# A change to a kernel

A Trainium2 kernel in raw Bass. Each change is traced through the code before it is run; then its result is given, and at the end why.

## The inputs

From the reference program:

~~~python
D_MODEL = 1024
BATCH = 1
SEQ = 256
DEPTH = 2
HEAD_DIM = 64
N_HEADS = D_MODEL // HEAD_DIM
D_FF = 4 * D_MODEL
DECAY_LORA = 64
AAA_LORA = 64
GATE_LORA = 160
N_SHIFT_MIX = 6
BLOCK_Q = 128
N_A_LAYERS = DEPTH // 2
N_B_LAYERS = DEPTH - N_A_LAYERS
NORM_EPS = 1e-6
GN_EPS = 64e-5
N_MIXERS = 2
NEG = -1e30
D_FF_2 = 4 * D_MODEL
RET_HEADS = 4
RET_DK = D_MODEL // RET_HEADS
RET_DV = 2 * RET_DK
RET_CHUNK = 128
RET_THETA = 10000.0
RET_IN = 2 * RET_HEADS * RET_DK + 2 * RET_HEADS * RET_DV
MOBA_HEADS = 8
MOBA_DH = D_MODEL // MOBA_HEADS
MOBA_BLOCK = 256
MOBA_TOPK = 3
MOBA_QCHUNK = 8
ROPE_THETA = 500000.0
ROPE_DIM = MOBA_DH // 4
MOBA_IN = 3 * MOBA_HEADS * MOBA_DH
_drawn_inputs = setup_inputs
def setup_inputs(seed=0):
    out = dict(first_inputs(seed))
    for name, value in second_inputs(seed + 1).items():
        if name != "x":
            out[name + "_2"] = value
    return out
def setup_inputs(seed=0):
    import zlib
    import numpy as np
    out = dict(_drawn_inputs(seed))
    spreads = {}
    factors = {'rwkv_w1': 8.0,
     'rwkv_w2': 8.0,
     'rwkv_a0': 2.977,
     'rwkv_a1': 3.052,
     'rwkv_a2': 3.171,
     'rwkv_k_k': 4.025,
     'rwkv_lnx_w': 2.787,
     'rwkv_lnx_b': 5.155,
     'kv_norm_g': 2.99,
     'k_norm_g': 5.84,
     'attn_norm_g': 5.918,
     'q_norm_g': 6.089,
     'ln_mlp_post_1_2': 2.787,
     'ln_mix_post_1_2': 2.904}
    for name, (base, spread) in spreads.items():
        noise = np.random.default_rng([zlib.crc32(name.encode()), seed]).standard_normal(out[name].shape)
        drawn = base * np.exp(spread * noise) if base else spread * noise
        out[name] = __import__('jax').numpy.asarray(drawn.astype(out[name].dtype))
    for name, factor in factors.items():
        out[name] = (out[name] * factor).astype(out[name].dtype)
    return out
~~~

## The kernel

This version passes the check below. Parts that the changes do not touch are left out, as marked.

~~~python
from contextlib import ExitStack
import numpy as np
import concourse.bass as bass
from concourse import mybir
F32 = mybir.dt.float32
F32R = mybir.dt.float32r
ACT = mybir.ActivationFunctionType
ALU = mybir.AluOpType
AXX = mybir.AxisListType.X
P = 128
D = 1024
T = 256
FF = 4096
MT = T // P
KT = D // P
RAW_RING, SPLIT_RING = 4, 2
UK, UN = 4, 512
# ... lines 18 to 83 left out
def constants():
# ... lines 85 to 99 left out
    h = np.arange(D) // HD
# ... lines 101 to 121 left out
def build(nc, a, out):
    with ExitStack() as ctx:
# ... lines 124 to 127 left out
        X = sb("X", [P, MT, D])
# ... lines 129 to 152 left out
        def gain(name, k):
            i = VECS.index(name)
# ... lines 155 to 160 left out
        post_ss = small[:, 8:12].rearrange("p (m n) -> p m n", m=2)
        post_ms, post_sd, post_rstd = small[:, 12:14], small[:, 14:16], small[:, 16:18]
        eps_col = small[:, 22:23]
        norm_v, norm_w = small[:, 24:26], small[:, 26:28]
# ... lines 165 to 168 left out
        XN, JUNK = at(4096, MT, D), at(6144, 2, UN)
# ... lines 170 to 178 left out
        w2s, a2s, g2a, g2b = at(10496, D), at(11520, D), at(12544, D), at(13568, D)
        QUARTER = GATE - P
        rT, kT, V, G = at(14592, KT, T), at(16640, KT, T), at(18688, MT, D), at(20736, MT, D)
# ... lines 182 to 190 left out
        Y = at(0, MT, D)
# ... lines 192 to 197 left out
        W = at(9264, D)
# ... lines 199 to 208 left out
        fK, fKP, fV, fQ = at(0, KT, T), at(8240, NH, T), at(12336, MT, D), at(14384, KT, T)
# ... lines 210 to 214 left out
        fO, fCAUSAL = at(22192, MT, D), at(7200, 384)
        rDEC, rCOS, rSIN = at(0, RET_H, T), at(1024, T), at(1280, T)
        rQ, rK = at(1536, RET_H, 2, T), at(7168, RET_H, 2, T)
        rV, rG = at(9216, MT, 2 * D), at(13312, MT, 2 * D)
# ... lines 219 to 221 left out
        POST = at(20224, 2, D)
# ... lines 223 to 225 left out
        mK, mV = at(7168, KT, T), at(9216, MT, D)
        mL, mE, mPT = at(11264, 2, 384), at(12032, 2, 384), at(12800, 2, 384)
        mO = at(13568, MT, D)
        raw_landed = [sem(f"raw_landed{i}") for i in range(RAW_RING)]
        hi_done, lo_done, unit_used = sem("hi_done"), sem("lo_done"), sem("unit_used")
# ... lines 231 to 241 left out
        row_ready, half_done = sem("row_ready"), sem("half_done")
        first_columns = sem("first_columns")
        differences, rate_weighted = sem("differences"), sem("rate_weighted")
        pss_done, pms_done, psd_done, ptmp_done = (sem(n) for n in (
            "pss_done", "pms_done", "psd_done", "ptmp_done"))
# ... lines 247 to 337 left out
        def _(act):
            done = [0]
            def hi_unit(u):
                act.wait_ge(raw_landed[u % RAW_RING], raw_full(u))
                for e in range(2):
                    ks = slice(e * UK // 2, (e + 1) * UK // 2)
                    if u >= SPLIT_RING:
                        act.wait_ge(unit_used, 2 * (u - SPLIT_RING) + e + 1)
# ... lines 346 to 364 left out
            def root(name):
                act.wait_ge(ms_done, ROOTS[name] + 1)
                act.activation(norm_sd, norm_v, ACT.Sqrt).then_inc(sd_done, 1)
            def norm_first():
# ... lines 369 to 371 left out
                act.activation(XM[0][:, 4:6].rearrange("p k t -> p (k t)"), X[:, 1, UN:D], ACT.Square,
# ... lines 373 to 375 left out
                for f in range(2):
                    s = slice(f * UN, (f + 1) * UN)
                    act.activation(XN[:, 1, s], X[:, 1, s], ACT.Copy, scale=norm_rstd[:, 1:2]).then_inc(xn_act, 1)
            def fetch(func, i=0):
                act.activation(small[:, i:i + 1], eps_col, func)
            def turn_hi(name, banks=None):
                i = TI[name]
                _, g, kt, _, half = TURNS[i]
                for b in banks or range(kt // 2):
                    act.wait_ge(turned, TURNED0[i] + b + 1)
                    if name == "attn":
                        act.wait_ge(turned_lo, SPLIT0[TI["kv"]] + b + 1)
                    src = bank_kt(turn_bank(name, b))
                    if g is None:
                        x = turn_slot(name, b)
                        act.activation(XH[:, x:x + 2], src, ACT.Copy).then_inc(turned_hi, 1)
                        continue
                    for j in range(2):
                        k = 2 * b + j
                        ins = act.activation(XH[:, half * KT + k], src[:, j], ACT.Copy, scale=gain(g, k))
                    ins.then_inc(turned_hi, 1)
            def read_chunk(name, n, put, ahead=False):
                g, kt = CHUNK0[name] + n, dict((q[0], q[1]) for q in GEMMS)[name]
                ue = U0[name] + (n + 1) * kt // UK
                hi_upto(ue + 1)
                act.wait_ge(unit_used, 2 * (ue))
                if ahead:
                    hi_upto(ue + 2)
                for j in range(2):
                    put(n, j, psum[(g % 2) * 2 + j]).then_inc(acc_read["act"], 1)
            def by_feature(dst):
                return lambda n, j, b: act.activation(
                    dst[:, 4 * n + 2 * j:4 * n + 2 * j + 2], b[:, :].rearrange("p (a t) -> p a t", a=2), ACT.Copy)
            def squared_and_scaled(dst, g):
                def put(n, j, b):
                    k = 4 * n + 2 * j
                    ins = act.activation(fSQ[:, k:k + 2], b[:, :].rearrange("p (a t) -> p a t", a=2), ACT.Square)
                    if n == 1 and j == 1:
                        ins.then_inc(sq_ready, 1)
                    for e in range(2):
                        ins = act.activation(dst[:, k + e], b[:, e * T:(e + 1) * T], ACT.Copy, scale=gain(g, k + e))
                    return ins
                return put
            def by_token_plain(dst):
                return lambda n, j, b: act.activation(dst[:, j, n * UN:(n + 1) * UN], b[:, :], ACT.Copy)
            def by_token(dst, func=ACT.Copy):
                return lambda n, j, b: act.activation(dst[:, j, n * UN:(n + 1) * UN], b[:, :], func,
                                                      scale=norm_rstd[:, j:j + 1])
            def mlp(i, after):
                b, name, t0 = U0[f"mlp{i}"], f"mlp{i}", 4 * MLP_STEPS * i
                def low_half(t):
                    if t % 4 < 3:
                        act.wait_ge(up_done, (t0 + t) // 4 * 3 + t % 4 + 1)
                    else:
                        act.wait_ge(unit_used, 2 * (b + (t - 3 if t > 3 else 2)))
                    if t0 + t >= 4:
                        act.wait_ge(up_sum, t0 + t - 3)
                    act.activation(UPL[:, t % 4], psum[up_bank(t)][:, T:2 * T], ACT.Copy).then_inc(up_low, 1)
                def hidden_hi(t):
                    act.wait_ge(square_done, t0 + t + 1)
                    act.activation(XH[:, KT + t % 8], HID[:, t % 4], ACT.Copy).then_inc(h_hi, 1)
                hi_upto(b + 2)
                for j in range(MLP_STEPS):
                    ua = b + (4 * j - 2 if j else 0)
                    hi_upto(ua + 3)
                    low_half(4 * j)
                    low_half(4 * j + 1)
                    low_half(4 * j + 2)
                    hi_upto(ua + 4)
                    low_half(4 * j + 3)
                    if 1 <= j <= 4:
                        square(name, j - 1)
                    hidden_hi(4 * j)
                    hidden_hi(4 * j + 1)
                    hidden_hi(4 * j + 2)
                    hidden_hi(4 * j + 3)
                    if j:
                        hi_upto(ua + 6)
                hi_upto(b + MLP_UNITS)
                if after:
                    hi_upto(b + MLP_UNITS + 1)
                    turn_hi(after, (0, 1))
                    hi_upto(b + MLP_UNITS + 2)
            def post_norm(i, u_of, bank0):
                order = squares_order(i)
                hi_upto(u_of(0) + 1)
                for q, (n, m) in enumerate(order):
                    if (q == 2 if i == 0 else q == 0) and i < 3:
                        hi_upto(u_of(1))
                        hi_upto(u_of(1) + 1)
                    if m == 0 and n:
# ... lines 467 to 482 stand in the diff
                act.wait_ge(sums_ms, i + 1)
                r = rn if i == 0 else frn
                act.activation(r, r, ACT.Sqrt).then_inc(sums_sd, 1)
            def head_exp(a0, h, L, E):
                act.wait_ge(maxed, a0 + h + 1)
                if h >= 2:
                    act.wait_ge(e_turned, a0 + h - 1)
                for m in range(MT):
                    c0, c1 = (0, P) if m == 0 else (P, 3 * P)
                    ins = act.activation(E[:, h % 2, c0:c1], L[:, h % 2, c0:c1], ACT.Exp,
                                         bias=att_nmax[:, h % 4, m:m + 1],
                                         accum_out=att_sum[:, h % 16, m:m + 1])
                ins.then_inc(expd, 1)
            def attention(a0, heads, L, E, PT, ring, name):
                for h in range(1, heads + 1):
                    if h < heads:
                        head_exp(a0, h, L, E)
                    if h >= 1:
                        g = h - 1
                        act.wait_ge(e_turned, a0 + g + 1)
                        if g >= ring:
                            act.wait_ge(av_prod, a0 + g - ring + 1)
                        act.activation(PT[:, g % ring], psum[2 + g % 2][:, 0:384], ACT.Copy).then_inc(pt_ready, 1)
            act.wait_ge(eps_ready, 1)
            fetch(ACT.Sqrt)
            norm_first()
            act.wait_ge(vecs_in, 16)
            def first_turned(b):
                act.wait_ge(turned, b + 1)
                for j in range(2):
                    k = 2 * b + j
                    ins = act.activation(hT[:, k], bank_kt(4 + b)[:, j], ACT.Copy, scale=gain("rwkv_norm_g", k))
                ins.then_inc(hT_ready, 1)
            def first_to_hi(b):
                act.wait_ge(first_mixed, b + 1)
                act.activation(XH[:, 2 * b:2 * b + 2], XM[0][:, 2 * b:2 * b + 2], ACT.Copy).then_inc(first_hi, 1)
            first_turned(0)
            hi_upto(1)
            first_to_hi(0)
            for b in range(1, 4):
                first_turned(b)
            hi_upto(2)
            for b in range(1, 4):
                first_to_hi(b)
            def mix_to_hi(order, half):
                act.wait_ge(mixed, order)
                act.activation(XH[:, half * KT:(half + 1) * KT], XM[order % 2], ACT.Copy).then_inc(mix_hi, 1)
            hi_upto(3)
            act.wait_ge(differences, 4)
            for k in range(KT):
                ins = act.activation(XA[:, k], xxT[:, k], ACT.Copy, scale=gain("mu4", k))
            ins.then_inc(rate_weighted, 1)
            read_chunk("k", 0, by_feature(kT))
            hi_upto(4)
            mix_to_hi(2, 1)
            read_chunk("k", 1, by_feature(kT))
            hi_upto(6)
            act.wait_ge(lora1, 2)
            for q, (dst, func) in enumerate(((tw, ACT.Tanh), (ta, ACT.Copy))):
                for e in range(2):
                    ins = act.activation(dst[e * LORA:(e + 1) * LORA, :], psum[4][q * LORA:(q + 1) * LORA, 0:T], func)
                ins.then_inc(lora1_act, 1)
            mix_to_hi(4, 0)
            read_chunk("v", 0, by_token_plain(V))
            def low_rank_out(q, dst, bias):
                for b in range(4):
                    act.wait_ge(lora2, 4 * q + b + 1)
                    for j in range(2):
                        ins = act.activation(dst[:, 2 * b + j], bank_kt(4 + b)[:, j], ACT.Sigmoid,
                                             bias=gain(bias, 2 * b + j))
                    ins.then_inc(lora2_read, 1)
            act.wait_ge(mixed, 5)
            low_rank_out(0, sT, "w0")
            act.wait_ge(prepared, 1)
            head_squares(0, KKR)
            hi_upto(U0["v"] + 4)
            act.wait_ge(lora1, 3)
            act.wait_ge(lora2_read, 4)
            act.wait_ge(mix_lo, 2)
            act.activation(lwT, sT, ACT.Copy, scale=-float(np.exp(-0.5))).then_inc(lw_ready, 1)
# ... lines 563 to 573 left out
            act.activation(E2, Lx, ACT.Exp, scale=-1.0).then_inc(exps_ready, 1)
# ... lines 575 to 579 left out
            for p in range(KT):
                ins = act.activation(sqT[:, p], aT[:, p], ACT.Identity, scale=gain("k_a", p), bias=key_rest[:, p:p + 1])
# ... lines 582 to 604 left out
            def norm_root(r):
                act.wait_ge(gn_ms, r + 1)
                act.activation(gn_var, gn_var, ACT.Sqrt).then_inc(gn_sd, 1)
# ... lines 608 to 610 left out
            for c in range(2):
# ... lines 612 to 635 left out
                for f in range(2):
                    act.wait_ge(t12_prod, 2 * c + f + 1)
                    act.activation(PM[c][0:HD, f], psum[6 + f][0:HD, :].rearrange("p (h s) -> p h s", h=KT),
                                   ACT.Copy, scale=-1.0).then_inc(t12_ready, 1)
# ... lines 640 to 644 left out
                for g in range(4):
# ... lines 646 to 649 left out
                    act.activation(SR[g % 2], psum[4][:, 0:256], ACT.Copy, scale=-1.0).then_inc(rhs_ready, 1)
# ... lines 651 to 685 left out
            fetch(ACT.Sqrt)
# ... lines 687 to 698 left out
            act.activation(fl[0:NH, :], fl[0:NH, :], ACT.Exp, scale=-1.0).then_inc(f_abs, 1)
            act.wait_ge(f_abs, 2)
            act.activation(fl[0:NH, :], fl[0:NH, :], ACT.Ln, bias=1.0).then_inc(f_ln, 1)
# ... lines 702 to 715 left out
            fetch(ACT.Sqrt)
# ... lines 717 to 734 left out
            def head_root(h):
                act.wait_ge(ret_ms, h + 1)
                act.activation(ret_sums[:, 2 * h:2 * h + 2], ret_sums[:, 2 * h:2 * h + 2], ACT.Sqrt).then_inc(ret_sd, 1)
# ... lines 738 to 743 left out
            fetch(ACT.Sqrt)
# ... lines 745 to 748 left out
            fetch(ACT.Sqrt, 28)
# ... lines 750 to 759 left out
            fetch(ACT.Sqrt, 30)
# ... lines 761 to 789 left out
            fetch(ACT.Sqrt)
# ... lines 791 to 798 left out
        def _(dve):
            done = [0]
            steps = [0]
            def step(ins):
                steps[0] += 1
                ins.then_inc(dve_step, 1)
                dve.wait_ge(dve_step, steps[0])
# ... lines 806 to 819 left out
            def stats(name):
                n = NORM0[TI[name]]
                dve.wait_ge(ss_done, 4 * (n + 1))
                step(dve.tensor_tensor(norm_ms, norm_ss[:, :, 0], norm_ss[:, :, 1], ALU.add))
                last = dve.tensor_scalar(norm_v, norm_ms, 1.0 / D, NORM_EPS, ALU.mult, ALU.add)
# ... lines 825 to 827 left out
                else:
                    step(last)
                if name in ("mlp0", "mlp1"):
                    last = dve.reciprocal(norm_w, norm_v)
                elif name in ("mlp2", "mlp3"):
                    last = dve.scalar_tensor_tensor(norm_w, norm_v, NORM_EPS, norm_v, ALU.mult, ALU.mult)
                else:
                    if name == "kv":
                        dve.tensor_scalar(norm_w, norm_v, HD * NORM_EPS, None, ALU.mult)
                    dve.wait_ge(sd_done, ROOTS[name] + 1)
                    last = dve.reciprocal(norm_rstd, norm_sd)
                last.then_inc(rstd_done, 1)
                dve.wait_ge(rstd_done, n + 1)
            def norm_first():
                dve.wait_ge(x_in[2], 16)
                step(dve.tensor_tensor(XN[:, 0, UN:D], X[:, 0, UN:D], X[:, 0, UN:D], ALU.mult))
                dve.tensor_reduce(norm_ss[:, 0, 1:2], XN[:, 0, UN:D], AXX, ALU.add).then_inc(ss_done, 1)
                stats("rwkv")
                for f in range(2):
                    s = slice(f * UN, (f + 1) * UN)
                    dve.tensor_scalar(XN[:, 0, s], X[:, 0, s], norm_rstd[:, 0:1], None, ALU.mult).then_inc(xn_ready, 1)
            def turn_lo(name, banks=None):
                i = TI[name]
                _, g, kt, _, half = TURNS[i]
                for b in banks or range(kt // 2):
                    dve.wait_ge(turned_hi, SPLIT0[i] + b + 1)
                    src = bank_kt(turn_bank(name, b))
                    k = turn_slot(name, b)
                    if g is None:
                        dve.tensor_tensor(XL[:, k:k + 2], src, XH[:, k:k + 2].bitcast(F32), ALU.subtract)\
                            .then_inc(turned_lo, 1)
                        continue
                    for j in range(2):
                        ins = dve.scalar_tensor_tensor(XL[:, k + j], src[:, j], gain(g, 2 * b + j),
                                                       XH[:, k + j].bitcast(F32), ALU.mult, ALU.subtract)
                    ins.then_inc(turned_lo, 1)
            def residual_chunks(name, after):
                for n in range(2):
                    g = CHUNK0[name] + n
                    ue = U0[name] + 3 + n
                    lo_upto(ue + 1)
                    if n:
                        turn_lo(after, (0, 1))
                    dve.wait_ge(unit_used, 2 * (ue))
                    for m in range(MT):
                        x = X[:, m, n * UN:(n + 1) * UN]
                        dve.tensor_tensor(x, x, psum[(g % 2) * 2 + m][:, :], ALU.add).then_inc(residual, 1)
            def mlp(i, after):
                b, name, t0 = U0[f"mlp{i}"], f"mlp{i}", 4 * MLP_STEPS * i
                def hidden(t):
                    dve.wait_ge(up_low, t0 + t + 1)
                    dve.tensor_tensor(UPZ[:, t % 2], psum[up_bank(t)][:, 0:T], UPL[:, t % 4], ALU.add)\
                        .then_inc(up_sum, 1)
                    dve.wait_ge(up_sum, t0 + t + 1)
                    dve.scalar_tensor_tensor(HID[:, t % 4], UPZ[:, t % 2], 0.0, UPZ[:, t % 2], ALU.max, ALU.mult)\
                        .then_inc(square_done, 1)
                def hidden_lo(t):
                    dve.wait_ge(h_hi, t0 + t + 1)
                    dve.tensor_tensor(XL[:, KT + t % 8], HID[:, t % 4], XH[:, KT + t % 8].bitcast(F32), ALU.subtract)\
                        .then_inc(h_lo, 1)
                lo_upto(b + 2)
                for j in range(MLP_STEPS):
                    ua = b + (4 * j - 2 if j else 0)
                    lo_upto(ua + 3)
                    hidden(4 * j)
                    hidden(4 * j + 1)
                    hidden(4 * j + 2)
                    lo_upto(ua + 4)
                    hidden(4 * j + 3)
                    for f in range(UK):
                        hidden_lo(4 * j + f)
                    if j:
                        lo_upto(ua + 6)
                    if j == 5:
                        stats(name)
                lo_upto(b + MLP_UNITS)
                if after:
                    for n in range(2):
                        if n:
                            lo_upto(b + MLP_UNITS + 1)
                            turn_lo(after, (0, 1))
                        dve.wait_ge(unit_used, 2 * (b + MLP_UNITS - 1 + n))
                        for m in range(MT):
                            x = X[:, m, n * UN:(n + 1) * UN]
                            dve.scalar_tensor_tensor(x, psum[2 + 2 * n + m][:, :], norm_w[:, m:m + 1], x,
                                                     ALU.mult, ALU.add).then_inc(residual, 1)
                    lo_upto(b + MLP_UNITS + 2)
                    turn_lo(after, (2, 3))
            def post_norm(i, ue, bank0, row):
                if i % 2 == 0:
# ... lines 918 to 963 stand in the diff
                dve.tensor_scalar(r, psum[bank][:, 0:T], scale, eps, ALU.mult, ALU.add).then_inc(sums_ms, 1)
            def head_inverses(i):
                r = rn if i == 0 else frn
                dve.wait_ge(sums_sd, i + 1)
                if i == 0:
                    step(dve.tensor_scalar(r, r, 1e-12, None, ALU.max))
                dve.reciprocal(r, r).then_inc(rn_ready, 1)
            def head_sums(i, scale, eps):
                head_means(i, scale, eps)
                head_inverses(i)
            def att_norm(a0, g, dh, O):
                per = 512 // (MT * dh)
                h0, h1 = g * per, (g + 1) * per
                dve.wait_ge(expd, a0 + h1)
                s = att_sum[:, h0:h1]
                step(dve.reciprocal(s, s))
                dve.wait_ge(av_prod, a0 + h1)
                src = psum[6 + g % 2][:, :].rearrange("p (h m d) -> p m h d", h=per, m=MT)
                for m in range(MT):
                    ins = dve.tensor_tensor(
                        O[:, m, h0 * dh:h1 * dh].rearrange("p (h d) -> p h d", h=per), src[:, m],
                        s[:, :, m:m + 1].broadcast_to((P, per, dh)), ALU.mult)
                ins.then_inc(att_out, 1)
            def attention(a0, heads, scale, L, CAUSAL, dh, O, name):
                per = 512 // (MT * dh)
                for h in range(heads + 4):
                    if h < heads:
                        dve.wait_ge(logits, a0 + h + 1)
                        if h >= 2:
                            dve.wait_ge(expd, a0 + h - 1)
                        dve.scalar_tensor_tensor(L[:, h % 2], psum[h % 2][:, 0:384], scale, CAUSAL,
                                                 ALU.mult, ALU.add).then_inc(masked, 1)
                        dve.wait_ge(masked, a0 + h + 1)
                        for m in range(MT):
                            c0, c1 = (0, P) if m == 0 else (P, 3 * P)
                            ins = dve.tensor_reduce(att_nmax[:, h % 4, m:m + 1], L[:, h % 2, c0:c1], AXX, ALU.max,
                                                    negate=True)
                        ins.then_inc(maxed, 1)
                    g = h - 4
                    if 0 <= g < heads - 1 and g % per == per - 1:
                        att_norm(a0, g // per, dh, O)
                turn_lo(name, (0, 1))
                att_norm(a0, 3, dh, O)
                lo_upto(U0[name] + 3)
                turn_lo(name, (2, 3))
            dve.memset(eps_col, NORM_EPS).then_inc(eps_ready, 1)
            norm_first()
            def mix_tiles(order, mu, ks):
                for k in ks:
                    ins = dve.scalar_tensor_tensor(XM[order % 2][:, k], xxT[:, k], gain(f"mu{mu}", k), hT[:, k],
                                                   ALU.mult, ALU.add)
                return ins
            def mix(order, mu):
                mix_tiles(order, mu, range(KT)).then_inc(mixed, 1)
            def mix_to_lo(j, order, half):
                dve.wait_ge(mix_hi, j)
                s = slice(half * KT, (half + 1) * KT)
                dve.tensor_tensor(XL[:, s], XM[order % 2], XH[:, s].bitcast(F32), ALU.subtract).then_inc(mix_lo, 1)
            def first_to_lo(b):
                dve.wait_ge(first_hi, b + 1)
                s = slice(2 * b, 2 * b + 2)
                dve.tensor_tensor(XL[:, s], XM[0][:, s], XH[:, s].bitcast(F32), ALU.subtract).then_inc(first_lo, 1)
            for b in range(4):
                s = slice(2 * b, 2 * b + 2)
                dve.wait_ge(hT_ready, b + 1)
                dve.tensor_tensor(xxT[:, s, 1:T], hT[:, s, 0:T - 1], hT[:, s, 1:T], ALU.subtract)
                dve.tensor_scalar(xxT[:, s, 0:1], hT[:, s, 0:1], -1.0, None, ALU.mult).then_inc(differences, 1)
                dve.wait_ge(differences, b + 1)
                mix_tiles(0, 2, range(2 * b, 2 * b + 2)).then_inc(first_mixed, 1)
                if b == 0:
                    lo_upto(1)
                    first_to_lo(0)
                if b == 2:
                    first_to_lo(1)
                    lo_upto(2)
                    first_to_lo(2)
            first_to_lo(3)
            mix_tiles(1, 1, range(2))
            lo_upto(3)
            mix_tiles(1, 1, range(2, KT)).then_inc(mixed, 1)
# ... lines 1044 to 1047 left out
            dve.tensor_tensor(XA, XA, hT, ALU.add).then_inc(mixed, 1)
# ... lines 1049 to 1058 left out
            dve.tensor_scalar(key_rest, vecs[:, VECS.index("k_a"), :], -1.0, 1.0, ALU.mult, ALU.add).then_inc(rest_ready, 1)
# ... lines 1060 to 1068 left out
            step(dve.memset(ones, 1.0))
            lw16 = lwT.rearrange("p k (c t) -> p (k c) t", c=2)
            for q in range(2 * KT):
                ins = dve.tensor_tensor_scan(Lx[:, q, 1:LW], ones, lw16[:, q], 0.0, ALU.mult, ALU.add)
            step(ins)
            Lc = Lx.rearrange("p (k c) t -> p k c t", c=2)
            step(dve.tensor_copy(mids, Lx[:, :, HD:HD + 1]))
            mid2 = mids.rearrange("p (k c) o -> p k (c o)", c=2)
            step(dve.tensor_tensor(state_scale, Lc[:, :, 0, P], mid2[:, :, 0], ALU.subtract))
            step(dve.tensor_tensor(state_scale, state_scale, mid2[:, :, 1], ALU.add))
# ... lines 1079 to 1094 left out
            step(dve.tensor_tensor(aT, kkT, aT, ALU.mult))
# ... lines 1096 to 1106 left out
            def prepare(c):
# ... lines 1108 to 1110 left out
                for f in range(2):
                    dve.wait_ge(turn_prod, 2 * c + f + 1)
                    step(dve.tensor_tensor(TI_[:, f], bank8(6 + f), eight(0), ALU.mult))
                    dve.tensor_tensor(TI_[:, f], TI_[:, f], eight(1), ALU.add).then_inc(ti_ready, 1)
# ... lines 1115 to 1151 left out
            def group_norm(r, part):
                y2 = Y[:, r // 2, (r % 2) * UN:(r % 2 + 1) * UN]
                y = y2.rearrange("p (h d) -> p h d", h=8)
                if part == 0:
                    dve.wait_ge(y_ready, 2 * r + 2)
                    step(dve.tensor_reduce(gn_mean, y, AXX, ALU.add))
                    step(dve.tensor_scalar(gn_mean, gn_mean, 1.0 / HD, None, ALU.mult))
                elif part == 1:
                    dve.tensor_tensor(y, y, gn_mean.unsqueeze(2).broadcast_to((P, 8, HD)), ALU.subtract)\
                        .then_inc(y_centred, 1)
                elif part == 2:
                    dve.wait_ge(y_squared, r + 1)
                    step(dve.tensor_reduce(gn_var, YQS[r].rearrange("p (h d) -> p h d", h=8), AXX, ALU.add))
                    dve.tensor_scalar(gn_var, gn_var, 1.0 / HD, GN_EPS, ALU.mult, ALU.add).then_inc(gn_ms, 1)
                elif part == 3:
                    dve.wait_ge(gn_sd, r + 1)
                    step(dve.reciprocal(gn_var, gn_var))
                    step(dve.tensor_tensor(y, y, gn_var.unsqueeze(2).broadcast_to((P, 8, HD)), ALU.mult))
                elif part == 4:
                    dve.wait_ge(gate_ready, r + 1)
                    step(dve.tensor_tensor(y2, y2, G[:, r // 2, (r % 2) * UN:(r % 2 + 1) * UN], ALU.mult))
                else:
                    v = W[:, (r % 2) * UN:(r % 2 + 1) * UN] if r >= 2 else V[:, 0, r * UN:(r + 1) * UN]
                    dve.tensor_tensor(y2, y2, v, ALU.add)\
# ... lines 1176 to 1259 left out
            step(dve.tensor_copy(fc[0:NH, :], psum[5][0:NH, T:2 * T]))
            step(dve.tensor_tensor(fz[0:NH, :], psum[5][0:NH, 0:T], fc[0:NH, :], ALU.add))
            step(dve.tensor_tensor(fz[0:NH, :], psum[6][0:NH, 0:T], fz[0:NH, :], ALU.mult))
            dve.tensor_scalar(fz[0:NH, :], fz[0:NH, :], fbias[0:NH, :], None, ALU.add).then_inc(f_z, 1)
# ... lines 1264 to 1269 left out
            step(dve.scalar_tensor_tensor(fz[0:NH, :], fz[0:NH, :], 0.0, fl[0:NH, :], ALU.min, ALU.subtract))
            step(dve.memset(fl, 1.0))
            step(dve.tensor_tensor_scan(fc[0:NH, :], fl[0:NH, :], fz[0:NH, :], 0.0, ALU.mult, ALU.add))
# ... lines 1273 to 1289 left out
            step(dve.tensor_tensor(rSIN, psum[6][:, 0:T], rSIN, ALU.mult))
            cos2 = rCOS.unsqueeze(1).broadcast_to((P, 2, T))
            sin2 = rSIN.unsqueeze(1).broadcast_to((P, 2, T))
            for i, (name, dst) in enumerate((("rq", rQ), ("rk", rK))):
                for n in range(2):
                    g = CHUNK0[name] + n
                    ue = U0[name] + 2 * (n + 1)
                    lo_upto(ue + 1)
                    dve.wait_ge(unit_used, 2 * (ue))
                    for j in range(2):
# ... lines 1300 to 1306 left out
                        dve.tensor_tensor(dst[:, h, 1], rB[s][:, 0], rA[s][:, 1], ALU.add).then_inc(rotated, 1)
                        if j == 0:
                            lo_upto(ue + 2)
# ... lines 1310 to 1317 left out
            def head_mean(h):
                dve.wait_ge(ret_ss, 2 * h + 2)
                q = ret_sums[:, 2 * h:2 * h + 2]
                dve.tensor_scalar(q, q, 1.0 / RET_DV, NORM_EPS, ALU.mult, ALU.add).then_inc(ret_ms, 1)
            def head_norm(h):
                q = ret_sums[:, 2 * h:2 * h + 2]
                dve.wait_ge(ret_sd, h + 1)
                step(dve.reciprocal(q, q))
# ... lines 1326 to 1368 left out
            step(dve.tensor_tensor(mSIN, psum[6][:, 0:T], mSIN, ALU.mult))
            dve.wait_ge(rope_zeroed, 1)
            cos2, sin2 = (v.unsqueeze(1).broadcast_to((P, 2, T)) for v in (mCOS, mSIN))
            def read_turned(name, dst, n):
                g, ue = CHUNK0[name] + n, U0[name] + 2 * (n + 1)
                lo_upto(ue + 1)
                dve.wait_ge(unit_used, 2 * (ue))
                for j in range(2):
# ... lines 1377 to 1382 left out
                    dve.tensor_tensor(x[both], x[both], tmp[both], ALU.add).then_inc(roped, 1)
                    if j == 0:
                        lo_upto(ue + 2)
# ... lines 1386 to 1398 left out
        def _(pool):
# ... lines 1400 to 1415 left out
            def gate(r):
# ... lines 1417 to 1428 left out
                pool.tensor_tensor(w, w, LNROW[:, 1, cols], ALU.add).then_inc(pool_step, 1)
# ... lines 1430 to 1486 left out
        def _(pe):
# ... lines 1488 to 1509 left out
            def feed_by_rows(name):
                for m in range(MT):
                    if m == 0:
                        pe.wait_ge(residual, RESIDUALS[name] - 2)
                    for b in range(2):
                        if m and b == 0:
                            pe.wait_ge(first_columns, FEEDS.index(name) - 5)
# ... lines 1517 to 1548 left out
            def chunk(name, n, form, half=0, kts=KT, ready=None, by_rows=False, mids=(), parts=None):
# ... lines 1550 to 1553 left out
                for kg in range(kts // UK):
# ... lines 1555 to 1559 left out
                    for k in range(UK):
# ... lines 1561 to 1568 left out
                        if parts:
                            if k % 2 == 0:
                                pe.wait_ge(lo_done, 2 * u + k // 2 + 1)
                                pair_by_parts(parts, kt // 2, [
# ... lines 1573 to 1575 left out
                                    for e in range(2) for f in range(UK)]).then_inc(unit_used, 1)
# ... lines 1577 to 1592 left out
                        if k % 2:
                            ins.then_inc(unit_used, 1)
                    if by_rows and kg == kts // UK - 1:
                        pe.wait_ge(lo_done, 2 * u + 2)
                        for m in range(MT):
# ... lines 1598 to 1602 left out
                            ins.then_inc(unit_used if m else half_done, 2 if m else 1)
# ... lines 1604 to 1609 left out
            def mlp(i, after):
                b, name, t0 = U0[f"mlp{i}"], f"mlp{i}", 4 * MLP_STEPS * i
                def up(u, j, kg):
                    for k2 in range(0, UK, 2):
                        kt = kg * UK + k2
                        pe.wait_ge(lo_done, 2 * u + k2 // 2 + 1)
                        if j == 0 and kt == 0 and i >= 2:
# ... lines 1617 to 1630 left out
                            ins.then_inc(unit_used, 1)
# ... lines 1632 to 1634 left out
                        for f in range(UK):
# ... lines 1636 to 1648 left out
                            if f == UK - 1:
                                ins.then_inc(unit_used, 1)
                            elif kt + 2 == KT:
                                ins.then_inc(up_done, 1)
                def down(u, n, j):
# ... lines 1654 to 1657 left out
                    for q in range(UK * MT):
# ... lines 1659 to 1666 left out
                        if by_rows and q == UK - 1:
                            ins.then_inc(half_done, 1)
                        if not by_rows and m and k % 2:
                            ins.then_inc(unit_used, 1)
                    if by_rows:
                        ins.then_inc(unit_used, 2)
# ... lines 1673 to 1681 left out
            def head_sums(i, sq):
# ... lines 1683 to 1687 left out
                if i:
                    pe.wait_ge(rstd_done, NORM0[TI["kv"]] + 1)
                    for m in range(MT):
                        ins = pe.matmul(psum[4][:, m * P:(m + 1) * P], norm_w[:, m:m + 1].broadcast_to((P, P)),
# ... lines 1692 to 1711 left out
            def attention(a0, heads, dh, q_of, k_of, E, PT, V_, name, O):
# ... lines 1713 to 1725 left out
                for h in range(heads + 3):
# ... lines 1727 to 1745 left out
                    elif g >= 0 and g % 2:
# ... lines 1747 to 1850 left out
            def r_tiles():
                g = CHUNK0["r"] + 1
                pe.wait_ge(acc_read["act"], READ_COUNT[g - 2][1])
                for kt in range(KT):
# ... lines 1855 to 1861 left out
                    if k % 2:
                        ins.then_inc(unit_used, 1)
# ... lines 1864 to 2023 left out
            def both_columns(name, ready, ahead, after=None):
                for kg in range(2):
                    for n in range(2):
# ... lines 2027 to 2030 left out
                        if kg == 0 and n == 0:
                            for b in range(2):
# ... lines 2033 to 2044 left out
                                ins.then_inc(unit_used, 1)
                            continue
                        for q in range(UK * MT):
# ... lines 2048 to 2060 left out
                            if by_rows and q == UK - 1:
                                ins.then_inc(half_done, 1)
                            if not by_rows and m and k % 2:
                                ins.then_inc(unit_used, 1)
                        if by_rows:
                            ins.then_inc(unit_used, 2)
# ... lines 2067 to 2197 left out
def laid_out(i):
    f = {k: np.asarray(v) for k, v in i.items()}
    o = {"x": f["x"].reshape(MT, P, D).transpose(1, 0, 2)}
# ... lines 2201 to 2210 left out
    o |= {n: rows[n].reshape(1, D) for n in ROWS}
# ... lines 2212 to 2214 left out
    o["wf"] = by_partition(np.concatenate([f["kv_w"][:, 2 * D::2], f["kv_w"][:, 2 * D + 1::2]], 1))
    o["f_bias"] = np.concatenate([f["kv_f_bias"].reshape(-1)[::2], f["kv_f_bias"].reshape(-1)[1::2]]).reshape(NH, 1)
    cols = np.arange(D).reshape(RET_H, P, 2).transpose(0, 2, 1).reshape(-1)
    ret, mo = f["w_in_0_2"], f["w_in_1_2"]
    w = {"r": f["rwkv_w_rkv"][0, 0], "k": f["rwkv_w_rkv"][0, 1], "v": f["rwkv_w_rkv"][0, 2],
         "rwo": f["rwkv_w_o"][0], "fk": f["kv_w"][:, :D], "fv": f["kv_w"][:, D:2 * D],
         "fq": f["attn_w_q"][0], "fo": f["attn_w_o"][0],
         "rq": ret[:, :D][:, cols], "rk": ret[:, D:2 * D][:, cols], "rv": ret[:, 2 * D:4 * D], "rg": ret[:, 4 * D:],
         "reo": f["w_out_0_2"], "mq": mo[:, :D], "mk": mo[:, D:2 * D], "mv": mo[:, 2 * D:], "mo": f["w_out_1_2"]}
# ... lines 2224 to 2230 left out
def kernel(**inputs):
# ... lines 2232 to 2237 left out
    out = nc.dram_tensor("out", (1, T, D), F32, kind="ExternalOutput").ap()
    build(nc, a, out)
    return run_bass_kernel_spmd(nc, [arrays], core_ids=[0]).results[0]["out"]
~~~

## The check

Each version is built for the chip and then run in the instruction-level simulator with its race detector on. The run must end, and the outputs must be finite and agree with the reference within bounds. A version can fail by a data race, a semaphore race, a deadlock, NaN or inf, wrong values, a read of memory that it has not written, or a refusal by the build. The simulator fills memory that was never written with NaN and refuses most reads of bytes that still belong to an earlier tile. The race detector takes semaphore waits and drains, with what follows from them, as order. Queue order serves between TensorE's matmuls and transposes, except in the row-tile case below; on another engine it does not order a compute instruction's write after an earlier compute instruction's read, whatever the distance. It also counts as data races, when nothing orders them, two engines on one PSUM bank and 32-partition quadrant, reads included; two matmuls from different row tiles of one tiling mode into one bank and quadrant; and two Pool instructions in which different Q7 cores both read or both write the same 16 partitions, the cores being counted from each operand's start partition. A wait on an engine's compute instruction covers its earlier compute instructions. Most reads of SBUF or PSUM bytes last written under another tensor's name are refused, padding included.

## Change 1, to the kernel above

~~~diff
--- before.py
+++ after.py
@@ -467,16 +467,17 @@
                         act.wait_ge(half_done, i + 1)
                     else:
                         act.wait_ge(unit_used, 2 * (u_of(n)))
-                    if i in (1, 2) and (n, m) == (0, 0):
-                        act.wait_ge(ptmp_done, 4 * i + 1)
+                    if i in (1, 2) and n == 0:
+                        act.wait_ge(ptmp_done, 4 * i + m + 1)
                     if n:
                         act.wait_ge(pss_done, 4 * i + order.index((0, m)) + 1)
                     act.activation(JUNK[:, m], psum[bank0 + 2 * n + m][:, :], ACT.Square,
                                    accum_out=post_ss[:, m, n:n + 1]).then_inc(pss_done, 1)
                     if n:
                         act.wait_ge(pms_done, 2 * i + m + 1)
-                        act.activation(post_sd[:, m:m + 1], post_ms[:, m:m + 1], ACT.Sqrt, scale=1.0 / D,
-                                       bias=norm_w[:, m:m + 1] if i % 2 else eps_col).then_inc(psd_done, 1)
+                        act.wait_ge(pss_done, 4 * i + q + 1)
+                        act.activation(post_sd[:, m:m + 1], post_ss[:, m, 1:2], ACT.Sqrt, scale=1.0 / D,
+                                       bias=post_ms[:, m:m + 1]).then_inc(psd_done, 1)
             def head_squares(i, src):
                 act.activation(KKSQ if i == 0 else fSQ, src, ACT.Square).then_inc(sq_ready, 1)
             def head_roots(i):
@@ -918,46 +919,39 @@
                     dve.wait_ge(post_in, 16 * (i + 2))
                 order = squares_order(i)
                 def gained(n, m):
-                    if i in (1, 2) and n == 0 and m == 0:
+                    if n == 0 and i in (1, 2):
                         dve.wait_ge(unit_used, 2 * (ue - 1))
                     else:
                         dve.wait_ge(pss_done, 4 * i + order.index((n, m)) + 1)
                     dve.tensor_tensor(PTMP[:, n, m], psum[bank0 + 2 * n + m][:, :], POST[:, row, n * UN:(n + 1) * UN],
                                       ALU.mult).then_inc(ptmp_done, 1)
                 lo_upto(ue)
-                gained(0, 0)
-                if i in (0, 3):
-                    gained(0, 1)
+                for m in range(MT):
+                    gained(0, m)
                 if i < 3:
                     lo_upto(ue + 1)
                 for m in range(MT):
-                    dve.wait_ge(pss_done, 4 * i + order.index((1, m)) + 1)
-                    dve.tensor_tensor(post_ms[:, m:m + 1], post_ss[:, m, 0:1], post_ss[:, m, 1:2], ALU.add)\
+                    dve.wait_ge(pss_done, 4 * i + order.index((0, m)) + 1)
+                    dve.scalar_tensor_tensor(post_ms[:, m:m + 1], post_ss[:, m, 0:1], 1.0 / D,
+                                             norm_w[:, m:m + 1] if i % 2 else eps_col, ALU.mult, ALU.add)\
                         .then_inc(pms_done, 1)
+                    gained(1, m)
+                    dve.wait_ge(psd_done, 2 * i + m + 1)
+                    step(dve.reciprocal(post_rstd[:, m:m + 1], post_sd[:, m:m + 1]))
+                    dve.wait_ge(ptmp_done, 4 * i + 3 + m)
                     if m and i < 3:
-                        dve.wait_ge(psd_done, 2 * i + m + 1)
-                        step(dve.reciprocal(post_rstd[:, m:m + 1], post_sd[:, m:m + 1]))
-                        dve.wait_ge(ptmp_done, 4 * i + (2 if i == 0 else 3))
                         for h, signal in enumerate((first_columns, residual)):
                             s = slice(h * T, (h + 1) * T)
                             dve.scalar_tensor_tensor(X[:, m, s], PTMP[:, 0, m, s], post_rstd[:, m:m + 1], X[:, m, s],
                                                      ALU.mult, ALU.add).then_inc(signal, 1)
-                        gained(1, m)
-                        dve.wait_ge(ptmp_done, 4 * i + 4)
                         x = X[:, m, UN:D]
                         dve.scalar_tensor_tensor(x, PTMP[:, 1, m], post_rstd[:, m:m + 1], x, ALU.mult, ALU.add)\
                             .then_inc(residual, 1)
                         continue
-                    gained(1, m)
-                    dve.wait_ge(psd_done, 2 * i + m + 1)
-                    step(dve.reciprocal(post_rstd[:, m:m + 1], post_sd[:, m:m + 1]))
-                    dve.wait_ge(ptmp_done, 4 * i + (3 + m if i in (0, 3) else 2 + 2 * m))
                     for n in range(2):
                         x = X[:, m, n * UN:(n + 1) * UN]
                         dve.scalar_tensor_tensor(x, PTMP[:, n, m], post_rstd[:, m:m + 1], x, ALU.mult, ALU.add)\
                             .then_inc(residual, 1)
-                    if m == 0 and i in (1, 2):
-                        gained(0, 1)
             def head_means(i, scale, eps):
                 r, bank = (rn, 2) if i == 0 else (frn, 4)
                 dve.wait_ge(sums_ready, i + 1)
~~~

### Trace

1. Hunks in order.
- ACT `post_norm`, first edit: for i in (1, 2), the `ptmp_done` wait now covers both n == 0 squares, at value `4*i + m + 1`.
- ACT, second edit: before the root it waits `pss_done, 4*i+q+1`. The root reads `post_ss[:, m, 1:2]` with bias `post_ms[:, m:m+1]`, where it read `post_ms` with bias `norm_w`/`eps_col`.
- DVE `gained`: for i in (1, 2), both n == 0 products wait only on `unit_used, 2*(ue-1)`. Both are issued before `lo_upto(ue + 1)`.
- DVE loop: `post_ms` becomes `post_ss0/D + (norm_w or eps_col)` after the square of (0, m) only. `gained(1, m)`, the reciprocal and the `ptmp_done, 4*i+3+m` wait serve both m. The late `gained(0, 1)` is gone.

2. Arithmetic. Old: `sqrt((s0+s1)/D + b)`. New: DVE forms `s0*(1/D) + b`, and ACT forms `sqrt(s1*(1/D) + post_ms)`. The two are equal up to rounding. The choice of b is `norm_w if i % 2 else eps_col` in both versions. All operands are [P, 1] columns in SBUF: the immediate is `1.0 / D`, in1 is a column, and the ACT bias is a per-partition operand, a form the Trainium skill's ScalarE page allows. Operands are legal.

3. Is `norm_w` ready on DVE? It is written in `stats(name)` for the mlp ("norm_w, norm_v, NORM_EPS, ..."), whose end is `last.then_inc(rstd_done, 1)` and `dve.wait_ge(rstd_done, n + 1)`. DVE has therefore waited for its own write. `eps_col` is written by DVE's memset with `eps_ready`. ACT waits on that before its roots, and DVE waits `sd_done` from a later ACT root in its first `stats`. Ordered by that chain.

4. `ptmp_done` counts. Increments within one call now come as (0,0), (0,1), (1,0), (1,1), i.e. 4i+1 to 4i+4. At i = 1, ACT's (0,0) waits 5, and (0,1) waits 6, which is exactly the second product. For m = 0 DVE waits 4i+3 = 7, covering PTMP[:,0,0] and PTMP[:,1,0]. For m = 1 it waits 8, covering all four. At i = 2 these are 9, 10, 11, 12. At i = 0 they are 3 and 4, and at i = 3, 15 and 16. The removed waits (`2 if i == 0 else 3`, and `4*i + 4`) are replaced by an equal or stronger one. No product is consumed early.

5. PSUM banks. Can DVE and ACT meet on bank0+1 for i in (1, 2)? DVE reads it in `gained(0, 1)`, and ACT squares it only after `ptmp_done, 4*i+2`. Bank0 is guarded by 4*i+1. While ACT squares bank0, DVE multiplies bank0+1, a different bank. For n = 1, `gained(1, m)` waits `pss_done` of (1, m), so ACT has finished that bank. For i in (0, 3) both n == 0 products wait for ACT's square, as before. No ACT/DVE collision remains.

6. Has PE finished bank0+1 when `unit_used >= 2*(ue-1)`? `u_of` is not shown at its call sites. ACT waits `2 * (u_of(n))` for both m of n = 0. The DVE schedule `lo_upto(ue)`, `lo_upto(ue + 1)` matches ACT's `hi_upto(u_of(0) + 1)`, `hi_upto(u_of(1) + 1)` with u_of(0) = ue-1. In printed PE code, `if not by_rows and m and k % 2: ins.then_inc(unit_used, 1)` fires after an m = 1 matmul, so a full unit means both rows are complete. The Trainium skill's TensorE page says matmuls complete in program order, so both banks hold final sums. This closes as far as the printed lines go.

7. `post_ss` and the root. ACT writes `post_ss[:, m, 1:2]` by accum_out with `pss_done`, its (q+1)th increment of the call. The new wait `4*i+q+1` is that increment, so the same-engine read is fenced. `post_ms` comes through `pms_done, 2*i+m+1`. DVE reads `post_ss[:, m, 0:1]` after `pss_done` of (0, m). Could the next call's square overwrite `post_ss` while the root reads it? The root increments `psd_done`, DVE waits for it before `residual`, PE feeds from `residual`, and ACT's next squares wait on `unit_used`. That path orders the write, and it equally covers the rewrites of `post_ms`, `post_rstd` and `norm_w`.

8. Deadlock, with the middle call i = 1. DVE's two `gained(0, m)` need only PE. ACT's `hi_upto(u_of(1) + 1)` needs unit ue-2 used, which does not wait on DVE's later half. DVE then supplies lo of unit ue, and PE finishes the n = 1 sums. ACT (1,0) squares and waits `pms_done` 3, which needs only the square of (0,0), now earlier than before. DVE's `gained(1, 0)` needs `pss_done` of (1,0), incremented before ACT's wait. Then the root, the reciprocal and two residuals follow. For m = 1, DVE's `pms_done` 4 needs the square of (0,1). ACT's (1,1) square does not await DVE's m = 0 work beyond what is already issued. If `squares_order` were (0,0), (1,0), (0,1), (1,1) the same chain holds, since `pms` for m = 0 no longer needs anything later. No cycle.

9. Reuse of banks and counts of `residual`. Old m = 0 residuals in i = 1, 2 preceded `gained(0, 1)`, and row 1's first updates preceded `gained(1, 1)`. Now all those bank reads come before those signals, so PE's waits on `residual` and `first_columns` guard more. `residual` rises by 2 for m = 0 and 2 for m = 1, plus one `first_columns`, as before. Call 3 gives four. Totals are unchanged.

10. Is PTMP[:, 0, 1] free earlier? Its definition is left out. It is written after unit ue-1 is used, which follows the attention or MLP consumers feeding PE, and its last readers from the previous call signalled `residual`. PTMP[:, 0, 0] is already written at that same wait. Any PE or DMA waits on `ptmp_done` in omitted lines cannot be checked. A full-call count such as 4i+4 stays valid.

11. JUNK[:, m]: the second write waits `pss_done` of (0, m), unchanged.

12. Weighing. No fault was met. The riskiest access is the earlier DVE read of bank0+1 for i in (1, 2). It is closed by `act.wait_ge(ptmp_done, 4 * i + m + 1)` against ACT, and by `unit_used, 2 * (ue - 1)` against PE. The remainder is in omitted lines that might depend on the old product order. The forecast is that the version passes.

Verdict before the run: it passes the check (chance of passing: 87 in 100).

### Result

The version passed the check. It also gave the right result on a Trainium2 chip.

## Why change 1 passed

A near version failed with a data race:

~~~text
PsumBankConflict: PSUM bank conflict (core 0): Activation READ(bank2) and the earlier DVE READ(bank2) both use PSUM bank 2, partitions 0-31, and nothing orders them: the earlier instruction is DVE instruction #966 and engine Activation is only synchronized with DVE instructions through #960.
Prior Instruction I-4850 : DVE TensorTensor wait:S[half_done]>=1 out=[dt.float32@arena_set+23296:[[24320, 128], [1, 512]]] in=[dt.float32@bank2_set:[[512, 128], [1, 512]], dt.float32@arena_set+20736:[[24320, 128], [1, 512]]] op=AluOpType.mult  update:S[ptmp_done]++1
[cut]
~~~

From that version to this one:

~~~diff
--- before.py
+++ after.py
@@ -468,6 +468,6 @@
                     else:
                         act.wait_ge(unit_used, 2 * (u_of(n)))
-                    if i in (1, 2) and (n, m) == (0, 0):
-                        act.wait_ge(ptmp_done, 4 * i + 1)
+                    if i in (1, 2) and n == 0:
+                        act.wait_ge(ptmp_done, 4 * i + m + 1)
                     if n:
                         act.wait_ge(pss_done, 4 * i + order.index((0, m)) + 1)
@@ -922,10 +922,6 @@
                     if n == 0 and i in (1, 2):
                         dve.wait_ge(unit_used, 2 * (ue - 1))
-                    elif n == 0:
+                    else:
                         dve.wait_ge(pss_done, 4 * i + order.index((n, m)) + 1)
-                    elif m == 0:
-                        dve.wait_ge(half_done, i + 1)
-                    else:
-                        dve.wait_ge(unit_used, 2 * ue)
                     dve.tensor_tensor(PTMP[:, n, m], psum[bank0 + 2 * n + m][:, :], POST[:, row, n * UN:(n + 1) * UN],
                                       ALU.mult).then_inc(ptmp_done, 1)
~~~

The easiest break is two engines reading one PSUM bank. ACT squares `psum[bank0 + 2 * n + m]` while DVE multiplies the same bank by `POST`. The message shows that reads against reads count, and the Trainium skill's PSUM page says such a pair collides on silicon too.

For n == 1, and for both n at i = 0 and 3, DVE reads only after `dve.wait_ge(pss_done, 4 * i + order.index((n, m)) + 1)`, the square's own increment. For n == 0 at i = 1 and 2, DVE reads first, and ACT waits `ptmp_done, 4 * i + m + 1`: 5 and 6, then 9 and 10.

The near version gave DVE `half_done, i + 1` for (1, 0). ACT's (1, 0) square waits for that same value, so both were released together. Its message shows exactly this at i = 0: `S[half_done]>=1`, a DVE multiply of bank2 into `ptmp_done`, an ACT read of bank2, and ACT ordered only through DVE #960, not #966. Restoring the `pss_done` branch closes the pair.

The near version's first hunk left ACT's (0, 1) square at i = 1 and 2 without a `ptmp_done` wait on DVE's product of that bank, but ACT's earlier wait `pms_done, 2 * i + 1`, after its (1, 0) square, covers that product: DVE raises it on a compute instruction after both `gained(0, m)`. That is no second conflict; for m = 1, `4 * i + m + 1` waits on the product directly.

The trace in hindsight. The forecast was right. Step 5 decided it, pairing each bank read with `ptmp_done` or `pss_done`.

Step 10 is false in "after unit ue-1 is used": at two increments a unit, `2 * (ue - 1)` means units through ue-2. Step 8 is false in "supplies lo of unit ue, and PE finishes the n = 1 sums": the near version's own wait, `2 * ue`, puts their end at unit ue-1.

Step 8 follows only i = 1. At i = 0 and 3 `gained(0, 1)` waits for its square before `pms_done`, so the order matters there, and `squares_order` is left out. Steps 6 and 10 also rest on left-out lines (`u_of`, the PTMP layout). The pass settles the deadlock and omitted-reader doubts.

To carry over. When a change moves one of two engines' reads of the same PSUM bank, check for every call index and row that one engine waits on the other's increment; a shared wait on the producing matmul releases both at once.
